# A change to a kernel

A Trainium2 kernel in Tile. Each change is traced through the code before it is run; then its result is given, and at the end why.

## The inputs

From the reference program:

~~~python
D_MODEL = 1024
BATCH = 1
SEQ = 1024
DEPTH = 1
CONV_WIDTH = D_MODEL // 2
CONV_KERNEL = 31
N_HEADS = 8
HEAD_DIM = 64
ATT_WIDTH = N_HEADS * HEAD_DIM
N_BRANCH = 2
D_FF = -(-8 * D_MODEL // (3 * 256)) * 256
IN_COLS = 2 * CONV_WIDTH + 3 * ATT_WIDTH + N_BRANCH * D_MODEL
Q_BLOCK = 128
EPS = 1e-6
kernel_name = "hybrid_conformer_stickbreaking_block"
_drawn_inputs = setup_inputs
def setup_inputs(seed: int = 0) -> dict:
    key = jax.random.key(seed)
    ks = jax.random.split(key, 20)
    D = D_MODEL
    return {
        "x": _normal(ks[0], (BATCH, SEQ, D), 1.0),
        "c": _normal(ks[1], (BATCH, D), 1.0),
        "ada_w": _normal(ks[2], (DEPTH, D, 6 * D), D ** -0.5),
        "ada_b": _normal(ks[3], (DEPTH, 6 * D), 0.02),
        "pre_mix_g": 1.0 + _normal(ks[4], (DEPTH, D), 0.02),
        "post_mix_g": 1.0 + _normal(ks[5], (DEPTH, D), 0.02),
        "pre_ffn_g": 1.0 + _normal(ks[6], (DEPTH, D), 0.02),
        "post_ffn_g": 1.0 + _normal(ks[7], (DEPTH, D), 0.02),
        "w_in": _normal(ks[8], (DEPTH, D, IN_COLS), D ** -0.5),
        "conv_w": _normal(ks[9], (DEPTH, CONV_KERNEL, CONV_WIDTH), CONV_KERNEL ** -0.5),
        "conv_b": _normal(ks[10], (DEPTH, CONV_WIDTH), 0.02),
        "conv_ln_g": 1.0 + _normal(ks[11], (DEPTH, CONV_WIDTH), 0.02),
        "conv_ln_b": _normal(ks[12], (DEPTH, CONV_WIDTH), 0.02),
        "w_conv_out": _normal(ks[13], (DEPTH, CONV_WIDTH, D), CONV_WIDTH ** -0.5),
        "w_att_out": _normal(ks[14], (DEPTH, ATT_WIDTH, D), ATT_WIDTH ** -0.5),
        "w_o": _normal(ks[15], (DEPTH, D, D), D ** -0.5),
        "w_ffn_in": _normal(ks[16], (DEPTH, D, 2 * D_FF), D ** -0.5),
        "w_ffn_out": _normal(ks[17], (DEPTH, D_FF, D), D_FF ** -0.5),
    }
def setup_inputs(seed=0):
    import zlib
    import numpy as np
    out = dict(_drawn_inputs(seed))
    spreads = {}
    factors = {'pre_mix_g': 4.644,
     'post_mix_g': 4.761,
     'pre_ffn_g': 4.712,
     'post_ffn_g': 23.298,
     'conv_b': 6.61,
     'conv_ln_g': 25.892,
     'conv_ln_b': 26.178}
    for name, (base, spread) in spreads.items():
        noise = np.random.default_rng([zlib.crc32(name.encode()), seed]).standard_normal(out[name].shape)
        drawn = base * np.exp(spread * noise) if base else spread * noise
        out[name] = __import__('jax').numpy.asarray(drawn.astype(out[name].dtype))
    for name, factor in factors.items():
        out[name] = (out[name] * factor).astype(out[name].dtype)
    return out
~~~

## The kernel

This version passes the check below. Parts that the changes do not touch are left out, as marked.

~~~python
from collections import deque
from contextlib import ExitStack
from itertools import count
import concourse.bass as bass
import concourse.tile as tile
from concourse import mybir
from concourse._compat import with_exitstack
from concourse.masks import make_identity
F32 = mybir.dt.float32
F32R = mybir.dt.float32r
BF16 = mybir.dt.bfloat16
AF = mybir.ActivationFunctionType
ALU = mybir.AluOpType
PSUM = bass.MemoryType.PSUM
DRAM = bass.MemoryType.DRAM
P = 128
D = 1024
T = 1024
KT = D // P
CH = 512
NCH = T // CH
HD = 64
TAPS = 31
CONVT = 4
PH = 8
CG = P // PH
NG = P // CG
TM = T // PH
SH = (TAPS - 2) // PH + 2
CVT = NG * SH * P // T
FT = 22
EPS = 1e-6
NEG = -1e30
W0_AT = (1, 2, 3)
SH_DVE = (6, 7)
LATER = 100000
NPL = 2
GORDER = (0, 1, 2, 3, 4, 5, 6, 7)
NXT = 7
NWT = 4
LN_PRI = 100
LN_DVE0 = ()
LN_DVE1 = ()
SILU_POOL = (3,)
LN_AT = 0
T_AT = (1, 1, 2, 2)
SUM_AT = {1: ((1, 7),)}
SOONER = 5000
A2_AT = (0, 4, 8, 8)
EARLY = 9
CORDER = [(0, 1, 2, 3)] * 6 + [(3, 2, 1, 0)] * 2
FH = FT // 2
NH = KT // 2
GT = 5
LASTJ = 2
AHEAD = 2
FIN_AT = (8, 8)
W2_AT = tuple(range(EARLY, EARLY + FH))
W2_LATER = 100
W_S3, W_S1, W_S2, W_S4 = range(4)
C_PRE1, C_POST1, C_PRE2, C_POST2 = 0, 8, 16, 24
C_ADAB = 32
C_CB = 80
C_LNG = C_CB + CONVT * NG
C_LNB = C_LNG + CONVT
C_CCOL = C_LNB + CONVT
NVEC = C_CCOL + KT
@with_exitstack
def tile_block(ctx: ExitStack, tc: tile.TileContext, xT, vecs, crow, ada1, ada2, win, wv, wcv, wat, wo, w1, w2, cvw, out):
    nc = tc.nc
    act, dve, pool, pe = nc.scalar, nc.vector, nc.gpsimd, nc.tensor
    def mkpool(stack, name, bufs=1, **kw):
        return stack.enter_context(tc.tile_pool(name=name, bufs=bufs, reuse_waits="tile", **kw))
    small = mkpool(ctx, "small")
    wp = mkpool(ctx, "wp", 3)
    hp = mkpool(ctx, "hp", 16)
    dp = ctx.enter_context(tc.tile_pool(name="dp", bufs=1, space=DRAM))
    x1_d = [dp.tile([P, T], F32, name=f"x1_d{k}") for k in range(KT)]
    o_d = [dp.tile([P, T], F32, name=f"o_d{k}") for k in range(4)]
    v_d = [dp.tile([NG, P, TM], F32, name=f"v_d{k}") for k in range(CONVT)]
    u_d = [dp.tile([NG, P, TM], F32, name=f"u_d{k}") for k in range(CONVT)]
    s_d = [dp.tile([P, T], F32, name=f"s_d{n}") for n in range(2 * KT)]
    t_d = [dp.tile([P, 4, 2, CH], F32, name=f"t_d{j}") for j in range(KT // 2)]
    e_d0 = [dp.tile([P, CH], F32, name=f"e_d0_{i}") for i in range(KT)]
    g_d = [dp.tile([P, 2, 2, CH], F32, name=f"g_d{k}") for k in range(FH)]
    w_d = [dp.tile([P, 4, 2, CH], F32, name=f"w_d{k}") for k in range(FH)]
    wo_d = [dp.tile([P, 2, T], F32, name=f"wo_d{n}") for n in range(KT)]
    we_d = [dp.tile([P, 2, T], F32, name=f"we_d{f}") for f in range(EARLY)]
    uid = count()
    def channels(t):
        return t.rearrange("g (c r) m -> (g c) (r m)", r=PH)
    def load(dst, src):
        nc.sync.dma_start(dst, src)
    def store(dst, src):
        nc.gpsimd.dma_start(dst, src)
    vec = small.tile([P, NVEC], F32, name="vec")
    with tc.high_priority(offset=3 * SOONER):
        load(vec, vecs)
    ident = small.tile([P, P], F32, name="ident")
    make_identity(nc, ident)
    identb = small.tile([P, P], BF16, name="identb")
    make_identity(nc, identb)
    ones = small.tile([P, P], F32, name="ones")
    pool.memset(ones, 1.0)
    zeros = small.tile([P, P], F32, name="zeros")
    pool.memset(zeros, 0.0)
    mask = small.tile([P, P], BF16, name="mask")
# ... lines 108 to 110 left out
    eps = small.tile([P, 1], F32, name="eps")
    pool.memset(eps, EPS)
    mod = small.tile([P, 48], F32, name="mod")
    scale1 = small.tile([P, KT], F32, name="scale1")
    scale2 = small.tile([P, KT], F32, name="scale2")
    gpost1 = small.tile([P, KT], F32, name="gpost1")
    gpost2 = small.tile([P, KT], F32, name="gpost2")
    def dot_c(w, cb, col, on_dve=True):
        if on_dve:
            dve.scalar_tensor_tensor(w, w, 1.0, cb, op0=ALU.mult, op1=ALU.mult, accum_out=mod[:, col:col + 1])
        else:
            pool.tensor_tensor(w, w, cb, op=ALU.mult)
            act.activation(w, w, AF.Copy, accum_out=mod[:, col:col + 1])
    def add_bias(c0, c1):
        dve.tensor_tensor(mod[:, c0:c1], mod[:, c0:c1], vec[:, C_ADAB + c0:C_ADAB + c1], op=ALU.add)
    def fold_scale(dst, sc_col, g_col, n=KT):
        dve.scalar_tensor_tensor(dst, mod[:, sc_col:sc_col + n], 1.0, vec[:, g_col:g_col + n],
                                 op0=ALU.add, op1=ALU.mult)
    def fold_gate(dst, ga_col, g_col):
        dve.tensor_tensor(dst, mod[:, ga_col:ga_col + KT], vec[:, g_col:g_col + KT], op=ALU.mult)
    def rstd_from(dst, m, a, ps_sum, n):
        act.activation(dst, ps_sum, AF.Abs_reciprocal_sqrt, bias=eps, scale=1.0 / n)
        act.activation(m, ps_sum, AF.Identity, bias=eps, scale=1.0 / n)
        dve.tensor_tensor(a, dst, dst, op=ALU.mult)
        dve.scalar_tensor_tensor(a, m, -0.5, a, op0=ALU.mult, op1=ALU.mult)
        dve.scalar_tensor_tensor(dst, a, 1.5, dst, op0=ALU.add, op1=ALU.mult)
    def copy_to(eng, dst, src):
        if eng is act:
            act.activation(dst, src, AF.Copy)
        else:
            eng.tensor_copy(dst, src)
    def load_w(src, name, hi_eng=act, lo_eng=pool):
        raw = wp.tile([P, T], F32, tag="wraw", name=f"{name}_raw")
        load(raw, src)
        hi = wp.tile([P, T], F32R, tag="whi", name=f"{name}_hi")
        lo = wp.tile([P, T], F32R, tag="wlo", name=f"{name}_lo")
        copy_to(hi_eng, hi, raw)
        lo_eng.tensor_tensor(lo, raw, hi, op=ALU.subtract)
        return hi, lo
    def gemm(banks, w, a, kts, woff=0):
        (whi, wlo), (ahi, alo) = w, a
        kl = list(kts)
        n = len(kl)
        for i, k in enumerate(kl):
            cols = slice(woff + i * P, woff + (i + 1) * P)
            for s, (st, mv) in enumerate(((whi, ahi), (whi, alo), (wlo, ahi))):
                for c, bank in banks.items():
                    pe.matmul(bank, st[:, cols], mv[k][:, c * CH:(c + 1) * CH], start=(i == 0 and s == 0),
                              stop=(i == n - 1 and s == 2))
    def keep_w(dst, w):
        for i in range(2):
            store(dst[:, i], w[i].bitcast(F32))
    def kept_w(src, name):
        w = tuple(wp.tile([P, T], F32R, tag=tag, name=f"{name}_{tag}") for tag in ("whi", "wlo"))
        for i in range(2):
            load(w[i].bitcast(F32), src[:, i])
        return w
# ... lines 168 to 173 left out
    def bank(name):
        return psm.tile([P, CH], F32, tag="main", name=name)
    def banks2(name):
        return {c: bank(f"{name}_{c}") for c in range(NCH)}
    sS = ctx.enter_context(ExitStack())
    sgp = mkpool(sS, "sgp")
    with ExitStack() as s0:
        p0 = mkpool(s0, "p0")
        ps0 = mkpool(s0, "ps0", space=PSUM)
        def sq_tile0(name):
            return p0.tile([P, T], F32, tag="sq", name=name, bufs=2)
        cb = sgp.tile([P, D], F32, name="cb", bufs=1)
        aws, xs, w0s = {}, [], []
        with tc.high_priority(offset=2 * SOONER):
            for k in range(KT):
                xk = p0.tile([P, T], F32, name=f"x{k}")
                load(xk, xT[k])
                xs.append(xk)
            load(cb, bass.AP(tensor=crow.tensor, offset=crow.offset, ap=[[0, P], [1, D]]))
        def load_ada(k):
            aws[k] = p0.tile([P, 2, D], F32, tag="ada_w", name=f"ada_w{k}", bufs=5)
            load(aws[k], ada1[k])
        pvar = [ps0.tile([P, CH], F32, tag="pvar", name=f"pvar{c}", bufs=2) for c in range(NCH)]
        psh = ps0.tile([P, KT], F32, name="psh")
        rstd = p0.tile([P, T], F32, name="rstd0")
        csil = small.tile([P, KT], F32, name="csil")
        sc1 = small.tile([P, KT], F32, name="sc1")
        with tc.high_priority(offset=3 * SOONER):
            act.activation(csil, vec[:, C_CCOL:C_CCOL + KT], AF.Sigmoid, bias=0.0, scale=1.0)
            dve.tensor_tensor(csil, csil, vec[:, C_CCOL:C_CCOL + KT], op=ALU.mult)
            dve.tensor_scalar(sc1, vec[:, C_ADAB + KT:C_ADAB + 2 * KT], 1.0, None, op0=ALU.add)
        with tc.high_priority(offset=SOONER):
# ... lines 206 to 210 left out
            for k in range(KT):
                if k == 0:
                    act.activation(rstd, xs[k], AF.Square)
                else:
                    sq = sq_tile0(f"sq{k}")
                    act.activation(sq, xs[k], AF.Square)
                    dve.tensor_tensor(rstd, rstd, sq, op=ALU.add)
            csig = sq_tile0("csig")
            act.activation(csig, cb, AF.Sigmoid, bias=0.0, scale=1.0)
            dve.tensor_tensor(cb, cb, csig, op=ALU.mult)
            warm = small.tile([P, 1], F32, name="warm")
            act.activation(warm, csig[:, 0:1], AF.Abs_reciprocal_sqrt, bias=eps, scale=0.0)
            for c in range(NCH):
                pe.matmul(pvar[c], ones, rstd[:, c * CH:(c + 1) * CH], start=True, stop=True)
        with tc.high_priority(offset=2 * SOONER):
            for c in range(NCH):
                m, a = (p0.tile([P, CH], F32, tag="nr", name=f"nr{c}{i}", bufs=4) for i in range(2))
                rstd_from(rstd[:, c * CH:(c + 1) * CH], m, a, pvar[c], D)
        q0b = banks2("pq0")
        k0b = {0: bank("pk0_0"), 1: psv.tile([P, CH], F32, tag="av", name="pk0_1")}
        gg0b = {c: ps0.tile([P, CH], F32, tag="pvar", name=f"pgg0_{c}", bufs=2) for c in range(NCH)}
        def gemm_k(banks, w, k):
            cols = slice(k * P, (k + 1) * P)
            for s, (st, mv) in enumerate(((0, 0), (0, 1), (1, 0))):
                for c, bank_ in banks.items():
                    pe.matmul(bank_, w[st][:, cols], h[mv][k][:, c * CH:(c + 1) * CH], start=(k == 0 and s == 0),
                              stop=(k == KT - 1 and s == 2))
        for k in range(KT):
            with tc.high_priority(offset=SOONER):
# ... lines 240 to 243 left out
                else:
                    for kt in range(KT):
                        pe.matmul(psh[:, k:k + 1], aws[k][:, 0, kt * P:(kt + 1) * P], csil[:, kt:kt + 1],
                                  start=(kt == 0), stop=(kt == KT - 1))
                    act.activation(shift, psh[:, k:k + 1], AF.Identity, bias=vec[:, C_ADAB + k:C_ADAB + k + 1],
# ... lines 249 to 254 left out
                hi, lo = (hp.tile([P, T], F32R, tag="act", name=f"{nm}{k}") for nm in ("hhi", "hlo"))
# ... lines 256 to 262 left out
        for c in range(NCH):
            sg = sgp.tile([P, CH], F32, tag="sg", name=f"sg0_{c}", bufs=2)
# ... lines 265 to 267 left out
    HK = KT // 2
    GPAIRS = GORDER[:KT - NPL]
    PLAIN = [2 * i + q for i in GORDER[KT - NPL:] for q in range(2)]
    B0 = {}
    def w_op(name, src, hi_eng, lo_eng):
        t = wp.tile([P, 2, CH], F32R, tag=("whi", "wlo")[next(uid) % 2], name=name)
        copy_to(hi_eng, t[:, 0], src)
        lo_eng.tensor_tensor(t[:, 1], src, t[:, 0], op=ALU.subtract)
        return t[:, 0], t[:, 1]
    def prod0(bank_, w, b):
        for j in range(HK):
            cols = slice(j * P, (j + 1) * P)
            if b[0] == "T":
                mvs = B0[b, j][:, 0], B0[b, j][:, 1]
            else:
                k = j + (HK if b in ("B21", "B22") else 0)
                cs = slice(CH, T) if b == "B22" else slice(0, CH)
                mvs = hhi[k][:, cs], hlo[k][:, cs]
            for s, (st, mv) in enumerate(((0, 0), (0, 1), (1, 0))):
                pe.matmul(bank_, w[st][:, cols], mvs[mv], start=(j == 0 and s == 0),
                          stop=(j == HK - 1 and s == 2))
    with ExitStack() as sC:
        pc = mkpool(sC, "pc")
        with ExitStack() as sA:
# ... lines 292 to 294 left out
            def glu(ct):
                u = pc.tile([P, T], F32, tag="u", name=f"u{ct}", bufs=1)
# ... lines 297 to 302 left out
                for c in range(NCH if ct else 0):
                    sg = sgp.tile([P, CH], F32, tag="sg", name=f"sg{ct}_{c}", bufs=2)
# ... lines 305 to 314 left out
            def conv(ct):
                ph = pc.tile([P, NG, SH - 1 + TM], F32, tag="ph", name=f"ph{ct}", bufs=1)
# ... lines 317 to 319 left out
                for hf in range(2):
                    cv = bank(f"pcv{ct}_{hf}")
                    o = sgp.tile([P, NG // 2, TM], F32, tag="sg", name=f"co{ct}_{hf}", bufs=2)
                    for gi in range(NG // 2):
                        g = hf * (NG // 2) + gi
                        for d in range(SH):
                            n, at = divmod((g * SH + d) * P, T)
                            if n == len(wts):
                                wts.append(wp.tile([P, T], F32, tag="wraw", name=f"cvw{ct}_{n}"))
                                load(wts[n], cvw[ct, n])
                            pe.matmul(cv[:, gi * TM:(gi + 1) * TM], wts[n][:, at:at + P],
                                      ph[:, g, SH - 1 - d:SH - 1 - d + TM], start=(d == 0), stop=(d == SH - 1))
                    for gi in range(NG // 2):
# ... lines 333 to 336 left out
            def v_half(hf):
                w = [load_w(wv[hf, g], f"wv{hf}_{g}", act, pool if hf else dve) for g in range(2)]
                tiles = []
                for tb in range(KT):
                    if tb % 2 == 0:
                        vslot = pa.tile([P, 2, 4, 2, HD], F32R, tag="vst", name=f"vst{hf}_{tb}", bufs=4)
# ... lines 343 to 356 left out
            def qk_pair(p):
                qs = [pc.tile([P, T], F32R, tag="qst", name=f"qst{p}_{i}", bufs=3) for i in range(2)]
                ks = [pc.tile([P, T], F32R, tag="kst", name=f"kst{p}_{i}", bufs=3) for i in range(2)]
                kl = [pc.tile([P, T], F32R, tag="klo", name=f"klo{p}_{i}", bufs=3) for i in range(2)]
                A, B = slice(0, HD), slice(HD, P)
# ... lines 362 to 387 left out
            def head(p, hh, qst, kst, klo, vts, oT):
# ... lines 389 to 394 left out
                for ci, c in enumerate(order):
                    if ci % 2 == 0:
                        av = psv.tile([P, CH], F32, tag="av", name=f"av{tag}_{c}")
# ... lines 398 to 400 left out
                    for sc in range(nsc - 1, -1, -1):
                        probs = []
                        for i in (2 * c, 2 * c + 1):
                            W = P * (i + 1)
                            if i not in kaps:
                                kaps[i] = pa.tile([P, T], F32, tag="kap", name=f"ka{tag}_{i}", bufs=2)
# ... lines 407 to 409 left out
                            beta = pa.tile([P, CH], F32, tag="beta", name=f"be{tag}_{i}_{sc}", bufs=4)
                            tcols = slice(i * P, (i + 1) * P)
                            z = psz.tile([P, CH], F32, tag="z", name=f"z{tag}_{i}_{sc}")
# ... lines 413 to 428 left out
                        for jp in range(min(c, 2 * sc + 1), 2 * sc - 1, -1):
                            tr = pst.tile([P, CH], F32, tag="tr", name=f"tr{tag}_{c}_{jp}")
                            for jj in range(2):
                                j = 2 * jp + jj
                                for ii in range(2):
                                    jo = (j - 4 * sc) * P
                                    src = zeros if (jp == c and jj == 1 and ii == 0) else probs[ii][:, jo:jo + P]
                                    o = jj * 256 + ii * P
                                    pe.transpose(tr[:, o:o + P], src, ident)
                            ahi = pa.tile([P, CH], F32R, tag="ahi", name=f"ahi{tag}_{c}_{jp}", bufs=2)
                            alo = pa.tile([P, CH], F32R, tag="alo", name=f"alo{tag}_{c}_{jp}", bufs=2)
                            act.activation(ahi, tr, AF.Copy)
                            dve.tensor_tensor(alo, tr, ahi, op=ALU.subtract)
                            for jj in range(2):
                                j = 2 * jp + jj
                                lhs = vts[j][:, hidx].rearrange("p a d -> p (a d)")
                                cols = slice(jj * 256, jj * 256 + 256)
                                pe.matmul(avc, lhs, ahi[:, cols], start=(jp == c and jj == 0), stop=False)
                                pe.matmul(avc, lhs, alo[:, cols], start=False, stop=(jp == 0 and jj == 1))
                    if ci % 2 == 1:
                        cs = slice((c // 2) * CH, (c // 2 + 1) * CH)
                        act.activation(oT[half, cs], av[other], AF.Copy)
                        dve.tensor_tensor(oT[half, cs], av[half], oT[half, cs], op=ALU.add)
            def attend(p, qk, vts):
                qs, ks, kl = qk
                oT = pa.tile([P, T], F32, tag="oT", name=f"oT{p}", bufs=1)
                nxt = None
                for hh in range(2):
                    with tc.high_priority(offset=SOONER):
                        head(p, hh, qs[hh], ks[hh], kl[hh], vts, oT)
                    if hh == 0 and p < 3:
                        nxt = qk_pair(p + 1)
                with tc.high_priority(offset=SOONER):
                    load(o_d[p], oT)
                return nxt
            a2 = deque(range(2 * KT, 6 * KT))
            def ada2_dots(n):
                for _ in range(n):
                    col = a2.popleft()
                    w = pa.tile([P, D], F32, tag="aw", name=f"ada2_{col}", bufs=2)
                    load(w, ada2[col - 2 * KT])
                    dot_c(w, cb, col)
            def t_ops(p):
                for j in range(HK):
                    if T_AT[j] != p:
                        continue
                    f = [wp.tile([P, T], F32, tag="wraw", name=f"f{q}_{j}") for q in range(2)]
                    dve.tensor_tensor(f[0], hhi[j], hlo[j], op=ALU.add)
                    dve.tensor_tensor(f[1], hhi[HK + j], hlo[HK + j], op=ALU.add)
                    b11, b12, b21, b22 = f[0][:, :CH], f[0][:, CH:], f[1][:, :CH], f[1][:, CH:]
                    dve.tensor_tensor(b11, b12, b11, op=ALU.subtract)
                    dve.tensor_tensor(b12, b22, b12, op=ALU.subtract)
                    dve.tensor_tensor(b22, b22, b11, op=ALU.subtract)
                    dve.tensor_tensor(b21, b21, b22, op=ALU.subtract)
                    for q, src in enumerate((b11, b12, b21, b22)):
                        o = wp.tile([P, 2, CH], F32R, tag=("whi", "wlo")[q % 2], name=f"fo{q}_{j}")
# ... lines 485 to 499 left out
            for n in PLAIN:
                gb = banks2(f"pg{n}")
                gemm(gb, load_w(win[20 + n], f"wg{n}"), h, range(KT))
                for c in range(NCH):
                    sg = sgp.tile([P, CH], F32, tag="sg", name=f"sg{n}_{c}", bufs=2)
# ... lines 505 to 512 left out
            for i in GPAIRS:
                raw = wp.tile([P, T], F32, tag="wraw", name=f"ew{i}")
                load(raw, win[20 + 2 * i])
                e = [sgp.tile([P, CH], F32, tag="sg", name=f"ee{q}_{i}", bufs=2) for q in range(2)]
# ... lines 517 to 526 left out
    with ExitStack() as sG:
        pg = mkpool(sG, "pg")
        psg = mkpool(sG, "psg", 4, space=PSUM)
        def ot(name, dt=F32):
            return pg.tile([P, 2, CH], dt, tag="op", name=name, bufs=16)
        def xt(name):
            return pg.tile([P, CH], F32, tag="x", name=name, bufs=NXT)
        def st(name):
            return pg.tile([P, CH], F32, tag="s", name=name, bufs=NWT)
        uidg = count()
        def bkg(name):
            if next(uidg) % 7 in (1, 4, 6):
                return bank(name)
            return psg.tile([P, CH], F32, tag="m", name=name)
        def flat(t):
            return t.rearrange("p a b -> p (a b)")
        def make_t(name, src, hi_eng, lo_eng):
            t = ot(name, F32R)
            copy_to(hi_eng, t[:, 0], src)
            lo_eng.tensor_tensor(t[:, 1], src, t[:, 0], op=ALU.subtract)
            return t
        for b, q in (("T2", 3), ("T3", 1), ("T4", 2), ("T1", 0)):
            for j in range(HK):
                t = ot(f"{b}o_{j}", F32R)
                load(t.bitcast(F32), t_d[j][:, q])
                B0[b, j] = t
        pairs, p1s = {}, {}
        def pair_load(i):
            wg = wp.tile([P, T], F32, tag="wraw", name=f"gw{i}a")
            load(wg, win[20 + 2 * i])
            wu = wp.tile([P, T], F32, tag="wraw", name=f"gw{i}b")
            load(wu, win[21 + 2 * i])
            pairs[i] = wg, wu
            p1s[i] = xt(f"ga{i}")
            load(p1s[i], e_d0[i])
        def sig_out(t, n, c):
            act.activation(t, t, AF.Sigmoid, bias=0.0, scale=1.0)
            load(s_d[n][:, c * CH:(c + 1) * CH], t)
        def other_five(i):
            wg, wu = pairs[i]
            p1 = p1s[i]
            a11, a12, a21, a22 = wg[:, :CH], wg[:, CH:], wu[:, :CH], wu[:, CH:]
            s1, s2, s3 = (st(f"g{nm}_{i}") for nm in ("s1", "s2", "s3"))
            v, w_, c21 = xt(f"gv_{i}"), xt(f"gw_{i}"), xt(f"gc_{i}")
            dve.tensor_tensor(s1, a21, a22, op=ALU.add)
# ... lines 572 to 576 left out
            k6 = bkg(f"k6_{i}")
            prod0(k6, s2o, "T2")
            dve.tensor_tensor(v, k6, p1, op=ALU.add)
            k7 = bkg(f"k7_{i}")
            prod0(k7, w_op(f"s3o_{i}", s3, act, pool), "T3")
            dve.tensor_tensor(w_, k7, v, op=ALU.add)
            k4 = bkg(f"k4_{i}")
            prod0(k4, w_op(f"a22_{i}", a22, act, dve), "T4")
            dve.tensor_tensor(c21, k4, w_, op=ALU.add)
            sig_out(c21, 2 * i + 1, 0)
            k5 = bkg(f"k5_{i}")
            prod0(k5, w_op(f"s1o_{i}", s1, act, pool), "T1")
            dve.tensor_tensor(v, k5, v, op=ALU.add)
            dve.tensor_tensor(w_, k5, w_, op=ALU.add)
            k3 = bkg(f"k3_{i}")
            prod0(k3, w_op(f"s4o_{i}", s4, act, dve), "B22")
            dve.tensor_tensor(v, k3, v, op=ALU.add)
            sig_out(v, 2 * i, 1)
            sig_out(w_, 2 * i + 1, 1)
        cacc, chi, clo, yc, wcs = [], [], [], [], {}
        def split_r(src, names, hi_eng, lo_eng):
            hi, lo = (hp.tile([P, T], F32R, tag="act", name=nm) for nm in names)
            copy_to(hi_eng, hi, src)
            lo_eng.tensor_tensor(lo, src, hi, op=ALU.subtract)
            return hi, lo
        def ln_all():
            for ct in range(CONVT):
                t = hp.tile([P, T], F32, tag="act", name=f"cr{ct}")
                load(t, channels(u_d[ct]))
                cacc.append(t)
            for c in range(NCH):
                cs = slice(c * CH, (c + 1) * CH)
                la, lm, ls = (hp.tile([P, 2, CH], F32, tag="act", name=f"l{nm}{c}") for nm in "ams")
# ... lines 610 to 614 left out
                pm = psg.tile([P, CH], F32, tag="ln", name=f"lnm{c}", bufs=1)
                pe.matmul(pm, ones, s0_, start=True, stop=True)
                act.activation(mean, pm, AF.Copy, bias=0.0, scale=1.0 / 512)
                for ct in range(CONVT):
# ... lines 619 to 624 left out
                pvv = psg.tile([P, CH], F32, tag="ln", name=f"lnv{c}", bufs=1)
                pe.matmul(pvv, ones, s1_, start=True, stop=True)
                rstd_from(s0_, lm[:, 1], s1_, pvv, 512)
                for ct in range(CONVT):
                    dve.tensor_tensor(cacc[ct][:, cs], cacc[ct][:, cs], s0_, op=ALU.mult)
            for ct in range(CONVT):
# ... lines 631 to 633 left out
                sg = hp.tile([P, T], F32, tag="act", name=f"csig{ct}")
                act.activation(sg, a, AF.Sigmoid, bias=0.0, scale=1.0)
                o = hp.tile([P, T], F32, tag="act", name=f"csil{ct}")
# ... lines 637 to 640 left out
        def y_conv(n):
            if n % 2 == 0:
                wcs[n // 2] = load_w(wcv[n // 2], f"wc{n}", act, dve)
            y = flat(ot(f"yc{n}"))
            load(y, s_d[n])
            yb = {c: bkg(f"pyc{n}_{c}") for c in range(NCH)}
            gemm(yb, wcs[n // 2], (chi, clo), range(4), woff=(n % 2) * CH)
            for c in range(NCH):
                cs = slice(c * CH, (c + 1) * CH)
                dve.tensor_tensor(y[:, cs], yb[c], y[:, cs], op=ALU.mult)
            yc.append(y)
        pair_load(GPAIRS[0])
        for q, i in enumerate(GPAIRS):
# ... lines 654 to 656 left out
            if q == LN_AT:
                with tc.high_priority(offset=LN_PRI):
                    ln_all()
        for ct in range(CONVT):
# ... lines 661 to 667 left out
        for p in range(4):
            of = wp.tile([P, T], F32, tag="wraw", name=f"of{p}")
# ... lines 670 to 695 left out
    def op_tile(name):
        nops[0] += 1
        if nops[0] <= 12:
            return po_.tile([P, 2, CH], F32R, tag="op", name=name, bufs=12)
        return hp.tile([P, 2, CH], F32R, tag="act", name=name)
    def make_op(name, src, hi_eng, lo_eng):
        t = op_tile(name)
        copy_to(hi_eng, t[:, 0], src)
        lo_eng.tensor_tensor(t[:, 1], src, t[:, 0], op=ALU.subtract)
        return t
    HK = KT // 2
    B = {}
    e_d = [dp.tile([P, 2, CH], F32, name=f"e_d{f}") for f in range(EARLY)]
    sD = ctx.enter_context(ExitStack())
    pv = mkpool(sD, "pv", 25)
    psd = mkpool(sD, "psd", 8, space=PSUM)
    def vt(name, dt=F32):
        return pv.tile([P, CH], dt, tag="v", name=name)
    def dbank(name):
        return psd.tile([P, CH], F32, tag="main", name=name)
    if True:
        def rstd_tile(name, ps_sum):
            r = vt(name)
            m, a = (vt(f"{name}{i}") for i in "ma")
            rstd_from(r, m, a, ps_sum, D)
            return r
        h2 = {}
        sums = {}
        def behind(ins, other):
            tc.add_manual_dep(ins.ins, other.ins.name, mybir.DependencyInfo(
                mybir.DependencyClass.NoSync, mybir.DependencyReason.SCHED_ONLY), reason="issue order")
        def w_o(c):
            ys = []
            acc = vt(f"ysum{c}")
            for n in range(KT):
                yb = dbank(f"pwo{c}_{n}")
                if c == 0:
                    w = load_w(wo[n], f"wo{n}", act, dve)
                    keep_w(wo_d[n], w)
                else:
                    w = kept_w(wo_d[n], f"wok{n}")
                gemm({c: yb}, w, (mhi, mlo), range(KT))
                if c == 0 and n == KT // 2:
                    keep_w(we_d[KT], load_w(w1[KT], f"we{KT}", act, dve))
                y = vt(f"y{c}_{n}")
                act.activation(y, yb, AF.Identity, bias=0.0, scale=gpost1[:, n:n + 1])
                if n == 0:
                    act.activation(acc, yb, AF.Square)
                else:
                    sq = vt(f"ysq{c}_{n}")
                    act.activation(sq, yb, AF.Square)
                    dve.tensor_tensor(acc, acc, sq, op=ALU.add)
                ys.append(y)
            return ys, acc
        def mid(c, ys, acc):
            cs = slice(c * CH, (c + 1) * CH)
            psq = dbank(f"psq{c}")
            sums[c, -1] = pe.matmul(psq, ones, acc, start=True, stop=True)
            rs = rstd_tile(f"yrs{c}", psq)
            acc2 = vt(f"xsum{c}") if c == 0 else None
            psx = dbank(f"psx{c}")
            for n in range(KT):
                y = ys[n]
                if n % 2 == 0:
                    xr2 = po_.tile([P, 2, CH], F32, tag="op", name=f"xr{c}_{n}", bufs=12)
                xr = xr2[:, n % 2]
                load(xr, xT[n][:, cs])
                dve.tensor_tensor(y, y, rs, op=ALU.mult)
                dve.tensor_tensor(y, y, xr, op=ALU.add)
                store(x1_d[n][:, cs], y)
                if c == 0 and n == 0:
                    act.activation(acc2, y, AF.Square)
                else:
                    if c == 0:
                        sq = vt(f"xsq{c}_{n}")
                    else:
                        if n % 2 == 0:
                            sq2 = hp.tile([P, 2, CH], F32, tag="act", name=f"xsq{c}_{n}")
                        sq = sq2[:, n % 2]
                    act.activation(sq, y, AF.Square)
                    if c == 0:
                        dve.tensor_tensor(acc2, acc2, sq, op=ALU.add)
                    else:
                        sums[c, n] = pe.matmul(psx, ones, sq, start=(n == 0), stop=(n == KT - 1))
            if c == 0:
                pe.matmul(psx, ones, acc2, start=True, stop=True)
            rs2 = rstd_tile(f"xrs{c}", psx)
            for n in (0, 4, 1, 5, 2, 6, 3, 7):
                y = ys[n]
                dve.tensor_tensor(y, y, rs2, op=ALU.mult)
                act.activation(y, y, AF.Identity, bias=mod[:, 24 + n:25 + n], scale=scale2[:, n:n + 1])
                h2[n, c] = y
                if c == 0:
                    B[("B11" if n < HK else "B21"), n % HK] = make_op(f"b{n}_0", y, dve, dve)
        mid(0, *w_o(0))
        y1 = w_o(1)
        with tc.high_priority(offset=300):
            mid(1, *y1)
        with tc.high_priority(offset=600):
            for j in range(HK):
                b11, b12, b21, b22 = h2[j, 0], h2[j, 1], h2[HK + j, 0], h2[HK + j, 1]
                t2 = vt(f"t2_{j}")
                dve.tensor_tensor(b11, b12, b11, op=ALU.subtract)
                dve.tensor_tensor(t2, b22, b11, op=ALU.subtract)
                dve.tensor_tensor(b21, b21, t2, op=ALU.subtract)
                B["T2", j] = make_op(f"t2_{j}o", t2, act, dve)
        with tc.high_priority(offset=500):
            for j in range(HK):
                B["T1", j] = make_op(f"t1_{j}o", h2[j, 0], act, dve)
        with tc.high_priority(offset=200):
            for j in range(HK):
                b12, b22 = h2[j, 1], h2[HK + j, 1]
                dve.tensor_tensor(b12, b22, b12, op=ALU.subtract)
                B["T3", j] = make_op(f"t3_{j}o", b12, act, dve)
        for j in range(HK):
            B["B22", j] = make_op(f"b22_{j}", h2[HK + j, 1], act, dve)
        for j in range(HK):
            B["T4", j] = make_op(f"t4_{j}o", h2[HK + j, 0], act, dve)
        for f in range(EARLY):
            wf = kept_w(we_d[f], f"wek{f}")
            e = [vt(f"e{f}_{i}") for i in range(2)]
            for i, bn in enumerate(("B11", "B21")):
                kb = dbank(f"ke{f}_{i}")
                for j in range(HK):
                    cols = slice(i * CH + j * P, i * CH + (j + 1) * P)
                    t = B[bn, j]
                    for q, (st, mv) in enumerate(((0, 0), (0, 1), (1, 0))):
                        last = pe.matmul(kb, wf[st][:, cols], t[:, mv], start=(j == 0 and q == 0),
                                  stop=(j == HK - 1 and q == 2))
                if i == 0:
                    act.activation(e[0], kb, AF.Copy)
                else:
                    dve.tensor_tensor(e[1], kb, e[0], op=ALU.add)
                store(e_d[f][:, i], e[i])
                for ins in SUM_AT.get(2 * f + i, ()):
                    behind(sums[ins], last)
    if True:
        def w_op(name, src, hi_eng, lo_eng):
            t = wp.tile([P, 2, CH], F32R, tag=("whi", "wlo")[next(uid) % 2], name=name)
            copy_to(hi_eng, t[:, 0], src)
            lo_eng.tensor_tensor(t[:, 1], src, t[:, 0], op=ALU.subtract)
            return t[:, 0], t[:, 1]
        def prod(bank_, w, b, first=True):
            hi, lo = w
            for j in range(HK):
                cols = slice(j * P, (j + 1) * P)
                t = B[b, j]
                for s, (st, mv) in enumerate(((hi, 0), (hi, 1), (lo, 0))):
                    pe.matmul(bank_, st[:, cols], t[:, mv], start=(first and j == 0 and s == 0),
                              stop=(j == HK - 1 and s == 2), skip_group_check=not first)
        def w2_forms(j):
            a11, a12, a21, a22 = (vt(f"w2r{q}_{j}") for q in range(4))
            for q, t in enumerate((a11, a12, a21, a22)):
                load(t, w2[j][:, q])
            def put(i, src):
                hi, lo = (vt(f"w2{nm}_{j}_{i}", F32R) for nm in "hl")
                copy_to(act, hi, src)
                dve.tensor_tensor(lo, src, hi, op=ALU.subtract)
                for q, t in enumerate((hi, lo)):
                    store(w_d[j][:, i, q], t.bitcast(F32))
# ... lines 856 to 863 left out
        for f in range(FT):
            wg = wp.tile([P, T], F32, tag="wraw", name=f"w1g{f}")
            load(wg, w1[f])
            wu = wp.tile([P, T], F32, tag="wraw", name=f"w1u{f}")
            load(wu, w1[FT + f])
            a11, a12, a21, a22 = wg[:, :CH], wg[:, CH:], wu[:, :CH], wu[:, CH:]
            def bk(nm):
                return dbank(f"{nm}_{f}")
            early = f < EARLY
            if early:
                s2 = vt(f"s2_{f}")
                with tc.high_priority(offset=1000 if f == 0 else 0):
                    dve.tensor_tensor(a11, a11, a21, op=ALU.subtract)
                    dve.tensor_tensor(a21, a21, a22, op=ALU.add)
# ... lines 878 to 881 left out
            ka, kc = bk("ka"), bk("kc")
            p1 = vt(f"p1_{f}")
            sil0 = vt(f"sil0_{f}")
            if early:
                load(p1, e_d[f][:, 0])
                load(sil0, e_d[f][:, 1])
            else:
                prod(ka, w_op(f"a11_{f}", a11, act, dve), "B11")
                act.activation(p1, ka, AF.Copy)
                kb = bk("kb")
                prod(kb, w_op(f"a12_{f}", a12, act, dve), "B21")
                dve.tensor_tensor(sil0, kb, p1, op=ALU.add)
            act.activation(sil0, sil0, AF.Silu, bias=0.0, scale=1.0)
            def take(dst, src):
                if early:
                    dve.tensor_tensor(dst, src, p1, op=ALU.add)
                else:
                    act.activation(dst, src, AF.Copy)
            if not early:
                s1 = vt(f"s1_{f}")
                dve.tensor_tensor(s1, a21, a22, op=ALU.add)
                s2 = vt(f"s2_{f}")
                dve.tensor_tensor(s2, s1, a11, op=ALU.subtract)
                s2o = w_op(f"s2o_{f}", s2, act, dve)
            prod(ka, s2o, "T2", early)
            u2 = vt(f"u2_{f}")
            take(u2, ka)
            if not early:
                s1o = w_op(f"s1o_{f}", s1, act, dve)
            prod(kc, s1o, "T1")
            w_ = vt(f"w_{f}")
            take(w_, kc)
            if not early:
                s3 = vt(f"s3_{f}")
                dve.tensor_tensor(s3, a11, a21, op=ALU.subtract)
            prod(ka, w_op(f"s3o_{f}", s3, act, dve), "T3", False)
            dve.tensor_tensor(w_, ka, w_, op=ALU.add)
            s4 = s2
            dve.tensor_tensor(s4, a12, s2, op=ALU.subtract)
            prod(kc, w_op(f"s4o_{f}", s4, act, dve), "B22", False)
            dve.tensor_tensor(u2, kc, u2, op=ALU.add)
            act.activation(u2, u2, AF.Silu, bias=0.0, scale=1.0)
            dve.tensor_tensor(w_, w_, u2, op=ALU.mult)
            store(g_d[f % FH][:, f // FH, 1], w_)
            prod(ka, w_op(f"a22_{f}", a22, act, dve), "T4", False)
            if early:
                dve.tensor_tensor(p1, ka, p1, op=ALU.add)
# ... lines 929 to 932 left out
            if f in W2_AT:
                with tc.high_priority(offset=-W2_LATER):
                    w2_forms(W2_AT.index(f))
    sD.close()
    with ExitStack() as sG:
        pg = mkpool(sG, "pg")
        psg = mkpool(sG, "psg", 4, space=PSUM)
        def g_tile(name):
            return po_.tile([P, 2, CH], F32, tag="op", name=name, bufs=12)
        def h_tile(name, dt=F32):
            return hp.tile([P, 2, CH], dt, tag="act", name=name)
        def x_tile(name):
            return pg.tile([P, 2, CH], F32, tag="xr", name=name, bufs=4)
        def bank(name):
            return psg.tile([P, CH], F32, tag="main", name=name)
        def op2(name, src, hi_eng, lo_eng, t=None):
            if t is None:
                t = pg.tile([P, 2, CH], F32R, tag="gt", name=name, bufs=GT)
            copy_to(hi_eng, t[:, 0], src)
            lo_eng.tensor_tensor(t[:, 1], src, t[:, 0], op=ALU.subtract)
            return t[:, 0], t[:, 1]
        def wop2(name, src, hi_eng, lo_eng):
            t = wp.tile([P, 2, CH], F32R, tag=("whi", "wlo")[next(uid) % 2], name=name)
            copy_to(hi_eng, t[:, 0], src)
            lo_eng.tensor_tensor(t[:, 1], src, t[:, 0], op=ALU.subtract)
            return t[:, 0], t[:, 1]
        ka = [psg.tile([P, CH], F32, tag="ka", name=f"ka_{n}") for n in range(NH)]
        def mm(dst, w, g, n, first, last, more=False):
            cols = slice(n * P, (n + 1) * P)
            for s, (st, mv) in enumerate(((0, 0), (0, 1), (1, 0))):
                pe.matmul(dst, w[st][:, cols], g[mv], start=first and s == 0, stop=last and s == 2,
                          skip_group_check=more)
        ahead = deque()
        def pull(n):
            while todo and len(ahead) < n:
                fn, j = todo.popleft()
                ahead.append(fn(j))
        def sweep(name, prep, first, kc=None):
            bks = [ka, kc or [bank(f"{name}_{n}") for n in range(NH)]]
            kept = []
            for j in range(FH):
                pull(1 + AHEAD)
                ops = prep(j, ahead.popleft())
                if j < FH - LASTJ:
                    for i in range(2):
                        for n in range(NH):
                            mm(bks[i][n], *ops[i], n, first[i] and j == 0, False, not first[i])
                else:
                    kept.append(ops)
# ... lines 982 to 987 left out
        def add(eng, o, a, b):
            eng.tensor_tensor(o, a, b, op=ALU.add)
        def sub(eng, o, a, b):
            eng.tensor_tensor(o, a, b, op=ALU.subtract)
        X = [g_tile(f"X{j}") for j in range(FH)]
        Y = [h_tile(f"Y{j}") for j in range(FH)]
        T4 = []
        def w_ready(j, i):
            t = wp.tile([P, 2, CH], F32R, tag=("whi", "wlo")[next(uid) % 2], name=f"w2f{i}_{j}")
            load(t.bitcast(F32), w_d[j][:, i])
            return t[:, 0], t[:, 1]
        def load1(j):
            x = X[j]
            w = wp.tile([P, 2, CH], F32, tag="wraw", name=f"wa_{j}")
            load(w, w2[j][:, :2])
            load(x, g_d[j][:, :, 0])
            return w
        def prep1(j, w):
            x = X[j]
            return [(wop2(f"wa11_{j}", w[:, 0], act, dve), op2(f"gb11_{j}", x[:, 0], act, dve)),
                    (wop2(f"wa12_{j}", w[:, 1], act, dve), op2(f"gb21_{j}", x[:, 1], act, dve))]
        def load2(j):
            x, y = X[j], Y[j]
            ws = w_ready(j, W_S2), w_ready(j, W_S1)
            load(y, g_d[j][:, :, 1])
            sub(dve, x[:, 0], y[:, 0], x[:, 0])
            return ws
        def prep2(j, ws):
            x, y = X[j], Y[j]
            t1 = op2(f"gt1_{j}", x[:, 0], act, dve)
            sub(dve, x[:, 0], y[:, 1], x[:, 0])
            return [(ws[0], op2(f"gt2_{j}", x[:, 0], act, dve)), (ws[1], t1)]
        def load3(j):
            x, y = X[j], Y[j]
            ws = w_ready(j, W_S3), w_ready(j, W_S4)
            sub(dve, y[:, 0], y[:, 1], y[:, 0])
            sub(dve, x[:, 1], x[:, 1], x[:, 0])
            return ws
        def prep3(j, ws):
            x, y = X[j], Y[j]
            r = [(ws[0], op2(f"gt3_{j}", y[:, 0], act, dve)), (ws[1], op2(f"gb22_{j}", y[:, 1], act, dve))]
            with tc.high_priority(offset=-LATER):
                T4.append(op2(f"gt4_{j}", x[:, 1], act, dve, h_tile(f"gt4_{j}", F32R)))
            return r
        def load4(j):
            w = wp.tile([P, 2, CH], F32, tag="wraw", name=f"wd_{j}")
            load(w[:, 0], w2[j][:, 3])
            return w
        def prep4(j, w):
            return (wop2 if j < 6 else op2)(f"wa22_{j}", w[:, 0], act, dve)
        todo = deque((fn, j) for fn in (load1, load2, load3, load4) for j in range(FH))
        ytile = {}
        def out_tiles(nm, alloc):
            for m in range(2):
                ytile[nm, m] = alloc[m](f"y{nm}_{m}")
            return [ytile[nm, n // 2][:, n % 2] for n in range(NH)]
        def sq_tile(name):
            return po_.tile([P, CH], F32, tag="wt", name=name, bufs=3)
        def sum_sq(name, ys):
            acc = pg.tile([P, CH], F32, tag="acc", name=name, bufs=2)
            for n, y in enumerate(ys):
                if n == 0:
                    act.activation(acc, y, AF.Square)
                else:
                    sq = sq_tile(f"{name}_{n}")
                    act.activation(sq, y, AF.Square)
                    add(dve, acc, acc, sq)
            return acc
        def finish(c, h, ps_sum, yy, last=None):
            n = ps_sum.shape[-1]
            cols = slice(h * n, (h + 1) * n)
            dcols = slice(c * CH + h * n, c * CH + (h + 1) * n)
            rs = pg.tile([P, CH], F32, tag="rs", name=f"frs{c}{h}", bufs=2)[:, :n]
            m, a = (sq_tile(f"frs{c}{h}{i}")[:, :n] for i in "ma")
            rstd_from(rs, m, a, ps_sum, D)
            for m in range(4):
                xr = xrs[c, m]
                y = ytile[yy[m // 2], m % 2]
                for i in range(2):
                    yi = y[:, i, cols]
                    if c == 0 and m < 2:
                        dve.tensor_tensor(yi, yi, rs, op=ALU.mult)
                    else:
                        src = last[2 * (m - 2) + i][:, cols] if last else yi
                        dve.scalar_tensor_tensor(yi, src, gpost2[:, 2 * m + i:2 * m + i + 1], rs, op0=ALU.mult,
                                                 op1=ALU.mult)
                    add(dve, yi, yi, xr[:, i, cols])
                load(out[2 * m:2 * m + 2, :, dcols].rearrange("n p t -> p n t"), y[:, :, cols])
        xrs = {}
        def load_x1(c, alloc):
            for m in range(4):
                t = alloc(f"xr{c}_{m}")
                for i in range(2):
                    load(t[:, i], x1_d[2 * m + i][:, c * CH:(c + 1) * CH])
                xrs[c, m] = t
        c11_d = dp.tile([P, NH, CH], F32, name="c11_d")
        c12 = out_tiles("c12", (h_tile, h_tile))
        c22 = out_tiles("c22", (h_tile, g_tile))
        b2 = sweep("pa", prep1, (True, True))
        c11 = out_tiles("c11", (x_tile, x_tile))
        for n in range(NH):
            act.activation(c11[n], ka[n], AF.Copy)
        for n in range(NH):
            add(dve, c11[n], b2[n], c11[n])
        with tc.high_priority(offset=-LATER):
            acc0 = sum_sq("acc0", c11)
            for m in range(2):
                load(c11_d[:, 2 * m:2 * m + 2], ytile["c11", m])
        kc = sweep("pb", prep2, (False, True))
        for n in range(NH):
            act.activation(c12[n], ka[n], AF.Copy)
# ... lines 1099 to 1105 left out
        W = CH // 2
        def mmh(dst, h, n, j, w):
            mm(dst, w, [t[:, h * W:(h + 1) * W] for t in T4[j]], n, False, j == FH - 1, True)
        A22 = []
        for j in range(FH):
            pull(1 + AHEAD)
            A22.append(prep4(j, ahead.popleft()))
            if j == FIN_AT[0]:
                load_x1(1, x_tile)
                ps1 = bank("fsum1")
                pe.matmul(ps1, ones, sum_sq("acc1", c12 + c22), start=True, stop=True)
            if j == FIN_AT[1]:
                finish(1, 0, ps1, ("c12", "c22"))
# ... lines 1119 to 1128 left out
        for h in range(2):
            cols = slice(h * W, (h + 1) * W)
            if h:
                for n in range(NH):
# ... lines 1133 to 1145 left out
def _col(v):
    import numpy as np
    return np.ascontiguousarray(np.asarray(v).reshape(-1, P).T)
def _tiles(w, width=P):
    import numpy as np
    k, n = w.shape
    return np.ascontiguousarray(w.reshape(k // P, P, n // width, width).transpose(2, 1, 0, 3)).reshape(
        n // width, P, (k // P) * width)
def kernel(**inputs):
# ... lines 1155 to 1175 left out
    def pair(w):
        return _tiles(w).reshape(4, 2, P, 512).transpose(0, 2, 1, 3).reshape(4, P, 1024)
# ... lines 1178 to 1197 left out
    for name, arr in host.items():
        arr = np.ascontiguousarray(arr)
        arrays[f"in_{name}_dram"] = arr
        args.append(nc.dram_tensor(f"in_{name}_dram", arr.shape, mybir.dt.from_np(arr.dtype), kind="ExternalInput").ap())
    args.append(nc.dram_tensor("out_0_dram", (KT, P, T), F32, kind="ExternalOutput").ap())
# ... lines 1203 to 1208 left out
~~~

## The check

Each version is built for the chip and then run in the instruction-level simulator with its race detector on. The run must end, and the outputs must be finite and agree with the reference within bounds. A version can fail by a data race, a semaphore race, a deadlock, NaN or inf, wrong values, a read of memory that it has not written, or a refusal by the build. The simulator fills memory that was never written with NaN and refuses most reads of bytes that still belong to an earlier tile. Tile gives a tile its slot at its first write; tiles of one tag take their slots in the order in which the code first writes them, while other ready work may be reordered; a deadlock over slots is found when the kernel is built.

## Change 1, to the kernel above

~~~diff
--- before.py
+++ after.py
@@ -44,7 +44,7 @@
 SILU_POOL = (3,)
 LN_AT = 0
 T_AT = (1, 1, 2, 2)
-SUM_AT = {1: ((1, 7),)}
+SUM_AT = {17: ((1, 7),)}
 SOONER = 5000
 A2_AT = (0, 4, 8, 8)
 EARLY = 9
~~~

### Trace

1. The diff has one hunk. `SUM_AT` changes from `{1: ((1, 7),)}` to `{17: ((1, 7),)}`. It is read only in `for ins in SUM_AT.get(2 * f + i, ()): behind(sums[ins], last)`, inside the `EARLY` loop. It touches no shape, index or semaphore directly. It moves one scheduling edge between two matmuls: one writes the bank `psx1` (pool `psd`, tag "main"), the other a `ke` bank of the same tag.

2. Does the key exist, or is the edge silently dropped? `for f in range(EARLY)` with `EARLY = 9` gives f = 0..8, and i is 0 or 1. The key `2 * f + i` runs 0..17. First trips: f=0 gives 0 and 1. Middle: f=4 gives 8 and 9. Last: f=8 gives 16 and 17. Key 17 is met once, at the very last product, `ke8_1`. `sums[1, 7]` is set by `sums[c, n] = pe.matmul(psx, ones, sq, ...)` at c=1, n=7, so the lookup succeeds and no KeyError arises.

3. Which way does the edge point? `behind(ins, other)` calls `tc.add_manual_dep(ins.ins, other.ins.name, ...)` with "issue order". The helper's name and its call put `sums[1, 7]` behind `last`. Before, the closing matmul of `psx1` followed the last matmul of `ke0_1`; now it follows the last matmul of `ke8_1`, after all 18 early products.

4. What waits for `sums[1, 7]`? It carries `stop=(n == KT - 1)` and completes `psx1`. `rs2 = rstd_tile(f"xrs{c}", psx)` reads that bank: `act.activation(dst, ps_sum, AF.Abs_reciprocal_sqrt, ...)` is the first write of `xrs1`, then `xrs1m` and `xrs1a` follow. All three come from `vt`, tag "v" of `pv`, 25 slots. After them in code order the same tag has `t2_0`..`t2_3`, written from `h2[j, 1]` values that need `rs2`. Then come `e0_0`, `e0_1`, `e1_0` and so on.

5. How many banks do the 18 products need? `psd` has 8 slots of `[P, CH]` F32, 2048 bytes each; the Trainium skill's PSUM page gives 8 banks of 2 KiB per partition, so this is the whole of PSUM. `psx1` was first written by `sums[1, 0]` and stays held until `rstd_from` has read it. At most 7 banks are left. First trips: `ke0_0`, `ke0_1`, `ke1_0`, ..., `ke3_0` can fill those 7. The eighth, `ke3_1`, needs an earlier `ke` bank released.

6. What releases `ke0_0`? `act.activation(e[0], kb, AF.Copy)` reads it and makes the first write of `e0_0`. Could that write go ahead of `xrs1`? Slots might be free: roughly 16 are held by the two sets of `y` tiles, out of 25. Free space is not the obstacle, though. Tiles of one tag are first written in code order, and `xrs1`, its two helpers and the `t2` tiles precede `e0_0` under tag "v". So `e0_0` cannot take its slot until `xrs1` has been written. `ke0_1` fares the same, since its reader writes `e0_1` and reads `e0_0`.

7. Following the chain: `xrs1` needs `sums[1, 7]`; that needs the last matmul of `ke8_1`; that needs the 18th early bank; that needs banks from `ke0_0` onward released; those need `e0_0`; that needs `xrs1`. The chain closes on itself.

8. Does the old value escape the same chain? With key 1, `sums[1, 7]` needs only `ke0_0` and `ke0_1`. With `psx1` that is three banks of 8, and no `e` tile is needed before those matmuls. Their operands `B11` and `B21` come from c=0 through `make_op(f"b{n}_0", ...)`. So `psx1` finishes, `xrs1` is written, then `e0_0`. The old edge is consistent; the chain appears once the product count exceeds 7.

9. Do priorities offer a way out? `mid(1, *y1)` sits under `tc.high_priority(offset=300)`, which affects choice among ready instructions; `sums[1, 7]` is not ready. The weights `kept_w(we_d[f], f"wek{f}")` rotate in `wp` with 3 slots and are freed by their products, so they neither cause nor break the cycle. Values, shapes and accumulation flags are unchanged, so no other fault competes. The left-out regions do not decide this: `mid`, `rstd_from`, `vt`, `dbank` and the early loop are all printed.

10. Weighing: the only fault found is a slot cycle between tags "v" and "main", present on every schedule that keeps the tag order. It would be met when the kernel is built, before any value is computed. The forecast is a deadlock. The remaining doubt is the edge's direction inside `add_manual_dep`, which the name `behind` supports.

Verdict before the run: it deadlocks (chance of passing: 6 in 100).

### Result

The version deadlocked.

~~~text
DeadlockException: Deadlock detected!
Tile w1u1_7672 (needed by I-7673, InstDMACopy from kernel.py::93) is waiting for a slot of tag 'wraw' of pool 'wp' (bufs=3); all of that tag's slots are held by w1g0_7567, w1g1_7670, w1u0_7569.
Tile wek6_whi_7459 (needed by I-7461, InstDMACopy from kernel.py::93) is waiting for a slot of tag 'whi' of pool 'wp' (bufs=3); all of that tag's slots are held by wek3_whi_7351, wek4_whi_7387, wek5_whi_7423.
Tile wek6_wlo_7460 (needed by I-7462, InstDMACopy from kernel.py::93) is waiting for a slot of tag 'wlo' of pool 'wp' (bufs=3); all of that tag's slots are held by wek3_wlo_7352, wek4_wlo_7388, wek5_wlo_7424.
Tile ke3_1_7372 (needed by I-7373, InstMatmult from kernel.py::823) is waiting for a slot of tag 'main' of pool 'psd' (bufs=8); all of that tag's slots are held by ke0_0_7249, ke0_1_7264, ke1_0_7285, ke1_1_7300, ke2_0_7321, ke2_1_7336, ke3_0_7357, psx1_7082.
If the tiles on a line above must be live at the same time, raise bufs= for their tag or give some of them another tag.
  line 1203, in kernel: with tile.TileContext(nc, schedule_with_timeline_sim=True) as tc:
~~~

## Trying a fix

Steps 5 to 7 found it: `ke3_1_7372` waits for "main" with 8 slots held by seven `ke` banks and `psx1_7082`. Key 17 set it off. The `e` tiles need a tag that does not queue behind `xrs1`; "wraw" of `wp` serves without new space.

~~~diff
--- before.py
+++ after.py
@@ -814,5 +814,6 @@
         for f in range(EARLY):
             wf = kept_w(we_d[f], f"wek{f}")
-            e = [vt(f"e{f}_{i}") for i in range(2)]
+            et = wp.tile([P, 2, CH], F32, tag="wraw", name=f"e{f}")
+            e = [et[:, i] for i in range(2)]
             for i, bn in enumerate(("B11", "B21")):
                 kb = dbank(f"ke{f}_{i}")
~~~

Key 17 stays. The `e` pairs fill 4096-byte "wraw" slots of `wp`, precede `w1g0` there and are freed by their stores, so seven `ke` banks rotate while `psx1` stays held. "v" then needs 16 `y`, three `xrs1` and four `t2` tiles, within 25. A dependence of an early product on `rs2` in left-out lines would close another cycle, but the printed operands come from c=0. A race on the new slot reuse is the smaller risk. Chance of passing: 85 in 100.

The patched version passed the check.

The run confirms that taking the `e` pairs out of tag "v" opens the cycle, with key 17 kept; the patched version was not run on a chip. The patch cures the fault and adds no edge between the matmuls. It gives up an overlap: `w1g0` now takes its "wraw" slot after all nine `e` pairs. A tag of their own would keep that overlap, if space allows.

## Why change 1 failed

The deciding rule is Tile's: tiles of one tag are first written in the order of the code, so a free slot of "v" does not let a later `e` tile pass `xrs1`. Before the change, key 1 protected these lines: the closing matmul of `psx1` then waited for two early products, whose banks fit beside `psx1` without any copy having to free one.

On a chip. The build stops while the instructions are being ordered, so no program exists and nothing reaches a chip.

The trace in hindsight. The forecast was right. Steps 5 to 7 decided it: the bank count and the return path through `e0_0` and `xrs1` both hold, and the patched version passed once that path was cut. No wait on tag "v" was listed, which fits step 6's remark that free space was not the obstacle. Step 10's doubt about the edge's direction is settled: `psx1` stays held while early banks fill.

To carry over. When an ordering edge delays the matmul that completes a PSUM bank, count the banks written up to and including the one that the edge's source writes, and check whether the copies that free them write tiles of a tag whose earlier tile needs the delayed bank.
